# A change to a kernel

A Trainium2 kernel in Tile. Each change is traced through the code before it is run; then its result is given, and at the end why.

## The inputs

From the reference program:

~~~python
D_MODEL = 2048
BATCH = 1
SEQ = 256
DEPTH = 1
MEM_LEN = 256
HEAD_DIM = 128
MOBA_HEADS = 8
MOBA_BLOCK = 256
MOBA_TOPK = 3
MOBA_Q_CHUNK = 16
DIL_CONFIGS = ((128, 1), (512, 4), (2048, 16))
DIL_HEADS_PER_GROUP = 4
MEM_HEADS = 4
MEM_HEAD_DIM = 256
ROPE_THETA = 10000.0
RMS_EPS = 1e-6
NEG = -1e30
N_BRANCH = 3
W_A = MOBA_HEADS * HEAD_DIM
W_B_QKV = len(DIL_CONFIGS) * DIL_HEADS_PER_GROUP * HEAD_DIM
W_B_OUT = DIL_HEADS_PER_GROUP * HEAD_DIM
W_M = MEM_HEADS * MEM_HEAD_DIM
IN_SPLITS = (W_A, W_A, W_A, W_A, W_B_QKV, W_B_QKV, W_B_QKV, W_B_OUT, W_M, W_M, N_BRANCH * D_MODEL)
IN_WIDTH = sum(IN_SPLITS)
D_MIX = D_MODEL
D_LRU = D_MIX // 2
D_RET = D_MIX - D_LRU
LRU_BLOCKS = 8
LRU_BLOCK_W = D_LRU // LRU_BLOCKS
CONV_W = 4
LRU_C = 8.0
RET_HEADS = 8
RET_HD = D_RET // RET_HEADS
CHUNK = 128
ROPE_BASE = 10000.0
D_FF = ((8 * D_MODEL + 3 * 256 - 1) // (3 * 256)) * 256
EPS = 1e-6
D_IN = 2 * D_LRU + 4 * D_RET
_drawn_inputs = setup_inputs
def setup_inputs(seed=0):
    out = dict(first_inputs(seed))
    for name, value in second_inputs(seed + 1).items():
        if name != "x":
            out[name + "_2"] = value
    return out
def setup_inputs(seed=0):
    import zlib
    import numpy as np
    out = dict(_drawn_inputs(seed))
    spreads = {}
    factors = {'norm_in_g': 4.155,
     'norm_mem_g': 8.0,
     'ln1_w_2': 2.993,
     'conv_b_2': 9.186,
     'gate_a_b_2': 64.0,
     'gate_x_b_2': 64.0,
     'ret_gn_w_2': 6.805,
     'ln2_w_2': 3.998,
     'final_norm_w_2': 7.622}
    for name, (base, spread) in spreads.items():
        noise = np.random.default_rng([zlib.crc32(name.encode()), seed]).standard_normal(out[name].shape)
        drawn = base * np.exp(spread * noise) if base else spread * noise
        out[name] = __import__('jax').numpy.asarray(drawn.astype(out[name].dtype))
    for name, factor in factors.items():
        out[name] = (out[name] * factor).astype(out[name].dtype)
    return out
~~~

## The kernel

This version passes the check below.

~~~python
from collections import deque
from contextlib import ExitStack
import numpy as np
import concourse.bass as bass
import concourse.tile as tile
from concourse import mybir
from concourse._compat import with_exitstack
F32 = mybir.dt.float32
F32R = mybir.dt.float32r
AF = mybir.ActivationFunctionType
ALU = mybir.AluOpType
AX = mybir.AxisListType
P = 128
S = 256
D = 2048
NT = 2
KD = D // P
NCH = 4
EPS = 1e-6
DFF = 5632
NSLOT = 28
PC = {}
_o = 0
for _n, _w in (("gmem", 16), ("gin", 16), ("gfin", 16), ("ln1", 16), ("ln2", 16), ("convw", 32),
               ("convb", 8), ("ba", 8), ("bx", 8), ("lam", 8), ("gn", 8)):
    PC[_n] = (_o, _w)
    _o += _w
NPAR = _o
CC = {}
_o = 0
for _n, _w in (("ident", 128), ("mask", 768), ("cos", 128), ("sin", 128)):
    CC[_n] = (_o, _w)
    _o += _w
NCONST = _o
@with_exitstack
def two_blocks(ctx: ExitStack, tc: tile.TileContext, x, xT, mem, memT, w_in, w_mem_kv, w_proj_a,
               w_proj_b, w_proj_m, w_out, w_in2, gaw, gxw, w_out2, w_gate, w_up, w_down,
               params, gfin_row, wfin_row, consts, decay, out):
    nc = tc.nc
    cp = ctx.enter_context(tc.tile_pool(name="cp", bufs=1))
    wp = ctx.enter_context(tc.tile_pool(name="wp", bufs=4))
    sp = ctx.enter_context(tc.tile_pool(name="sp", bufs=NSLOT))
    tp = ctx.enter_context(tc.tile_pool(name="tp", bufs=2))
    mmp = ctx.enter_context(tc.tile_pool(name="mmp", bufs=4, space=bass.MemoryType.PSUM))
    scp = ctx.enter_context(tc.tile_pool(name="scp", bufs=1, space=bass.MemoryType.PSUM))
    trp = ctx.enter_context(tc.tile_pool(name="trp", bufs=2, space=bass.MemoryType.PSUM))
    V = nc.vector
    A = nc.scalar
    def slot(shape, name, dt=F32):
        return sp.tile(shape, dt, tag="s4", name=name)
    def w512(name, shape=(P, 512)):
        return tp.tile(list(shape), F32, tag="w512", name=name, bufs=5)
    def small(shape, name, bufs=2):
        return tp.tile(shape, F32, tag=name, name=name, bufs=bufs)
    def f32(ap):
        return ap.bitcast(F32)
    urgent = deque()
    queue = deque()
    done = set()
    def later(key, *pieces, q=queue):
        for i, p in enumerate(pieces):
            q.append((key if i == len(pieces) - 1 else None, p))
    def soon(key, *pieces):
        later(key, *pieces, q=urgent)
    def pause():
        pass
    def issue():
        key, piece = (urgent or queue).popleft()
        piece()
        if key is not None:
            done.add(key)
    def need(key):
        while key not in done:
            issue()
    par = cp.tile([P, NPAR], F32, name="par")
    nc.sync.dma_start(par, params)
    cst = cp.tile([P, NCONST], F32, name="cst")
    ident = cst[:, 0:P]
    mask = cst[:, CC["mask"][0]:CC["mask"][0] + 768].rearrange("p (a b) -> p a b", a=2)
    causal = mask[:, 1, 0:P]
    cosT = cst[:, CC["cos"][0]:CC["cos"][0] + 128].rearrange("p (t d) -> p t d", t=2)
    sinT = cst[:, CC["sin"][0]:CC["sin"][0] + 128].rearrange("p (t d) -> p t d", t=2)
    mhalf = cp.tile([P, 8], F32, name="mhalf")
    V.memset(mhalf, -0.5)
    def pc(name, i=0, n=1):
        o = PC[name][0] + i
        return par[:, o:o + n]
    class Lhs:
        def __init__(self):
            self.chunks = []
        def add(self, name):
            hi = slot([P, 4, S], name + "h", F32R)
            lo = slot([P, 4, S], name + "l", F32R)
            key = f"{name}#{len(done)}#{len(queue)}#{len(urgent)}#{len(self.chunks)}"
            self.chunks.append((hi, lo, key))
            return self.chunks[-1]
        def __call__(self, kt):
            hi, lo, key = self.chunks[kt // 4]
            need(key)
            return hi[:, kt % 4], lo[:, kt % 4]
    def gemm(name, w, r0, nk, col0, lhs, fine=False, tail=False, rate=1):
        ps = [mmp.tile([P, 512], F32, tag="mm", name=name) for _ in range(NT)]
        n_tail = 8 if tail else 0
        held = []
        def products(kt, t, hi, lo):
            xh, xl = lhs(kt)
            c = slice(t * P, (t + 1) * P)
            nc.tensor.matmul(ps[t], xh[:, c], hi, start=(kt == 0), stop=False)
            nc.tensor.matmul(ps[t], xh[:, c], lo, start=False, stop=False)
            nc.tensor.matmul(ps[t], xl[:, c], hi, start=False, stop=(kt == nk - 1))
        for g in range(0, nk, 4):
            n4 = min(4, nk - g)
            raw = wp.tile([P, 4, 512], F32, tag="raw", name="raw", bufs=3)
            cuts = (0, 1, 2, 4) if fine and g == 0 else (0, n4)
            if fine and g:
                lhs(g)
            for a, b in zip(cuts, cuts[1:]):
                if fine and g == 0:
                    lhs.fetch(0, a, b)
                nc.sync.dma_start(
                    raw[:, a:b],
                    w[r0 + (g + a) * P:r0 + (g + b) * P, col0:col0 + 512].rearrange("(k p) n -> p k n", p=P))
            for h in range(0, n4, 2):
                hi = wp.tile([P, 2, 512], F32R, tag="hi", name="hi")
                lo = wp.tile([P, 2, 512], F32R, tag="lo", name="lo")
                cuts = (0, 1, 2) if fine and g + h == 0 else (0, 2)
                for a, b in zip(cuts, cuts[1:]):
                    A.activation(hi[:, a:b], raw[:, h + a:h + b], AF.Copy)
                    V.tensor_tensor(out=lo[:, a:b], in0=raw[:, h + a:h + b], in1=f32(hi[:, a:b]), op=ALU.subtract)
                for k in range(2):
                    kt = g + h + k
                    if kt >= nk - n_tail:
                        held.append((kt, hi[:, k], lo[:, k]))
                        continue
                    for t in range(NT):
                        products(kt, t, hi[:, k], lo[:, k])
                for _ in range(rate):
                    if urgent or queue:
                        issue()
        for t in range(NT):
            for kt, hi, lo in held:
                products(kt, t, hi, lo)
        return ps
    def square_sum(src, acc):
        junk = w512("junk")
        A.activation(junk, src, AF.Square, accum_out=acc)
    def rstd_from(ss, name, r=None):
        n = ss.shape[1]
        v = small([P, n], name + "v", 1)
        V.reduce_sum(v, ss, axis=AX.X)
        V.tensor_scalar(out=v, in0=v, scalar1=1.0 / D, scalar2=EPS, op0=ALU.mult, op1=ALU.add)
        if r is None:
            r = cp.tile([P, n], F32, name=name)
        nc.gpsimd.tensor_tensor(out=r, in0=v, in1=mhalf[:, 0:n], op=ALU.pow)
        return r
    def half_of(r, name):
        h = cp.tile([P, NT], F32, name=name)
        V.tensor_scalar(out=h, in0=r, scalar1=0.5, scalar2=None, op0=ALU.mult)
        return h
    def split(hi, lo, src, gain=None):
        if gain is None:
            A.activation(hi, src, AF.Copy)
            V.tensor_tensor(out=lo, in0=src, in1=f32(hi), op=ALU.subtract)
        else:
            A.activation(hi, src, AF.Copy, scale=gain)
            V.scalar_tensor_tensor(out=lo, in0=src, scalar=gain, in1=f32(hi), op0=ALU.mult, op1=ALU.subtract)
    def flat(ap):
        return ap.rearrange("p k s -> p (k s)")
    def transposed(name, blocks):
        ps = trp.tile([P, 512], F32, tag="tr", name=name)
        for i, b in enumerate(blocks):
            nc.tensor.transpose(ps[:, i * P:(i + 1) * P], b, ident)
        return ps
    def next_lhs(lhs, name, src, gains=None, gain=None):
        hi, lo, key = lhs.add(name)
        def piece(k2):
            ty = transposed("trm", [src[:, t, (2 * k2 + k) * P:(2 * k2 + k + 1) * P]
                                    for k in range(2) for t in range(NT)])
            d = slice(2 * k2, 2 * k2 + 2)
            if gains is None:
                split(flat(hi[:, d]), flat(lo[:, d]), ty, gain)
            else:
                for k in range(2):
                    n = 2 * k2 + k
                    split(hi[:, n], lo[:, n], ty[:, k * S:(k + 1) * S], gains[:, n:n + 1])
        soon(key, lambda: piece(0), lambda: piece(1))
    def load_T(src, gname, nm, apart=False):
        lhs = Lhs()
        raws = {}
        def fetch(c, a=0, b=4):
            if c not in raws:
                raws[c] = slot([P, 4, S], nm + "raw")
            nc.sync.dma_start(raws[c][:, a:b],
                              src[c * 512 + a * P:c * 512 + b * P].rearrange("(k p) s -> p k s", p=P))
        lhs.fetch = fetch
        for c in range(NCH):
            hi, lo, key = lhs.add(f"{nm}{c}")
            def piece(c=c, hi=hi, lo=lo):
                if c or not apart:
                    fetch(c)
                for k in range(4):
                    split(hi[:, k], lo[:, k], raws[c][:, k], pc(gname, 4 * c + k))
            later(key, piece)
        return lhs
    def token_stats(src, nm, key, r, hr):
        ss = small([P, NT, NCH], nm + "ss", 1)
        def piece(c):
            t_ = slot([P, NT, 512], nm + "tok")
            nc.sync.dma_start(t_, src.rearrange("(t p) d -> p t d", p=P)[:, :, c * 512:(c + 1) * 512])
            for t in range(NT):
                square_sum(t_[:, t], ss[:, t, c:c + 1])
        def last():
            rstd_from(ss, nm + "r", r)
            if hr is not None:
                V.tensor_scalar(out=hr, in0=r, scalar1=0.5, scalar2=None, op0=ALU.mult)
        later(key, *[lambda c=c: piece(c) for c in range(NCH)], last)
    def evac_T(ps, r, dst):
        for t in range(NT):
            tmp = w512("ev")
            A.activation(tmp, ps[t], AF.Copy, scale=r[:, t:t + 1])
            def piece(t=t, tmp=tmp):
                tr = transposed("trq", [tmp[:, i * P:(i + 1) * P] for i in range(4)])
                A.activation(dst[:, :, t * P:(t + 1) * P], tr.rearrange("p (k c) -> p k c", k=4), AF.Copy)
            soon(None, piece)
    def evac_v(ps, r, name):
        dst = slot([P, NT, 512], name)
        for t in range(NT):
            A.activation(dst[:, t], ps[t], AF.Copy, scale=r[:, t:t + 1])
        return dst
    def evac_silu(ps, hr, name):
        dst = slot([P, NT, 512], name)
        for t in range(NT):
            th = w512("th")
            A.activation(th, ps[t], AF.Tanh, scale=hr[:, t:t + 1])
            V.scalar_tensor_tensor(out=dst[:, t], in0=th, scalar=1.0, in1=ps[t], op0=ALU.add, op1=ALU.mult)
        return dst
    def rope_tables(r, nm):
        cs = cp.tile([P, NT, 64], F32, name=nm + "c", tag="ropec")
        sn = cp.tile([P, NT, 64], F32, name=nm + "s", tag="ropes")
        for t in range(NT):
            V.tensor_scalar(out=cs[:, t], in0=cosT[:, t], scalar1=r[:, t:t + 1], scalar2=None, op0=ALU.mult)
            V.tensor_scalar(out=sn[:, t], in0=sinT[:, t], scalar1=r[:, t:t + 1], scalar2=None, op0=ALU.mult)
        return cs, sn
    def evac_rope(ps, tables, name):
        cs, sn = tables
        dst = slot([P, 4, S], name)
        for t in range(NT):
            src = ps[t].rearrange("p (h e d) -> p h e d", h=4, e=2)
            a = w512("ra", (P, 4, 2, 64))
            b = w512("rb", (P, 4, 2, 64))
            ct = cs[:, t].unsqueeze(1).unsqueeze(1).to_broadcast([P, 4, 2, 64])
            st = sn[:, t].unsqueeze(1).to_broadcast([P, 4, 64])
            V.tensor_tensor(out=a, in0=src, in1=ct, op=ALU.mult)
            V.tensor_tensor(out=b[:, :, 0], in0=src[:, :, 1], in1=st, op=ALU.mult)
            V.tensor_tensor(out=b[:, :, 1], in0=src[:, :, 0], in1=st, op=ALU.mult)
            V.tensor_tensor(out=a[:, :, 0], in0=a[:, :, 0], in1=b[:, :, 0], op=ALU.subtract)
            V.tensor_tensor(out=a[:, :, 1], in0=a[:, :, 1], in1=b[:, :, 1], op=ALU.add)
            def piece(t=t, a=a):
                tr = transposed("trq", [a[:, i].rearrange("p e d -> p (e d)") for i in range(4)])
                A.activation(dst[:, :, t * P:(t + 1) * P], tr.rearrange("p (k c) -> p k c", k=4), AF.Copy)
            soon(None, piece)
        return dst
    def prob_tile(name):
        return tp.tile([P, 768], F32, tag="prob", name=name)
    def pt_tile(name):
        return tp.tile([P, 768], F32, tag="pt", name=name)
    def inverse(l, hr, shape, name):
        rl = small(shape, name)
        V.reciprocal(rl, l)
        if len(shape) == 2:
            V.tensor_tensor(out=rl, in0=rl, in1=hr, op=ALU.mult)
        else:
            V.tensor_tensor(out=rl, in0=rl, in1=hr.unsqueeze(1).to_broadcast(shape), op=ALU.mult)
        return rl
    r_mem = cp.tile([P, NT], F32, name="r_mem")
    r_x = cp.tile([P, NT], F32, name="r_x")
    hr_x = cp.tile([P, NT], F32, name="hr_x")
    lm = load_T(memT, "gmem", "mn", apart=True)
    later(None, lambda: nc.sync.dma_start(cst, consts))
    mkT, mv, qmT, zm = [], [], [], []
    pm = [gemm("mk", w_mem_kv, 0, KD, 0, lm, fine=True)]
    token_stats(mem, "mem", "r_mem", r_mem, None)
    pm.append(gemm("mk", w_mem_kv, 0, KD, 512, lm))
    need("r_mem")
    for c in range(2):
        mkT.append(slot([P, 4, S], "mkT"))
        evac_T(pm[c], r_mem, mkT[c])
    lx = load_T(xT, "gin", "hn")
    token_stats(x, "x", "r_x", r_x, hr_x)
    for c in range(2):
        mv.append(evac_v(gemm("mv", w_mem_kv, 0, KD, 1024 + c * 512, lm), r_mem, "mv"))
    for c in range(2):
        ps = gemm("qm", w_in, 0, KD, 9216 + c * 512, lx)
        need("r_x")
        qmT.append(slot([P, 4, S], "qmT"))
        evac_T(ps, r_x, qmT[c])
    for c in range(2):
        zm.append(evac_silu(gemm("zm", w_in, 0, KD, 10240 + c * 512, lx), hr_x, "zm"))
    tabs = rope_tables(r_x, "rx")
    def mem_attention(lhs, c):
        scale = 256.0 ** -0.5
        hi, lo, key = lhs.add(f"ym{c}")
        st = {}
        def scores():
            sc = scp.tile([P, 2, NT, S], F32, tag="sc", name="scm")
            for i in range(2):
                for t in range(NT):
                    for k in range(2):
                        nc.tensor.matmul(sc[:, i, t], qmT[c][:, 2 * i + k, t * P:(t + 1) * P],
                                         mkT[c][:, 2 * i + k], start=(k == 0), stop=(k == 1))
            mx = small([P, 2, NT], "mx")
            V.reduce_max(mx, sc, axis=AX.X)
            nb = small([P, 2, NT], "nb")
            V.tensor_scalar(out=nb, in0=mx, scalar1=-scale, scalar2=None, op0=ALU.mult)
            l = small([P, 2, NT], "l")
            pr = tp.tile([P, 2, NT, S], F32, tag="prob", name="probm")
            for i in range(2):
                for t in range(NT):
                    A.activation(pr[:, i, t], sc[:, i, t], AF.Exp, scale=scale, bias=nb[:, i, t:t + 1],
                                 accum_out=l[:, i, t:t + 1])
            st["pr"] = pr
            st["rl"] = inverse(l, hr_x, [P, 2, NT], "rl")
        def turn(i):
            pr = st["pr"]
            tr = transposed("trp", [pr[:, i, t, m * P:(m + 1) * P] for m in range(2) for t in range(NT)])
            pt = pt_tile("ptm")
            A.activation(pt[:, 0:512], tr, AF.Copy)
            st["pt"] = pt
        def values(i):
            pt, rl = st["pt"], st["rl"]
            o = trp.tile([P, NT, S], F32, tag="tr", name="om")
            for t in range(NT):
                for m in range(2):
                    nc.tensor.matmul(o[:, t], pt[:, m * S + t * P:m * S + (t + 1) * P],
                                     mv[c][:, m, i * S:(i + 1) * S], start=(m == 0), stop=(m == 1))
            y = w512("ym", (P, NT, S))
            for t in range(NT):
                V.scalar_tensor_tensor(out=y[:, t], in0=o[:, t], scalar=rl[:, i, t:t + 1],
                                       in1=zm[c][:, t, i * S:(i + 1) * S], op0=ALU.mult, op1=ALU.mult)
            st["y"] = y
        def finish(i):
            y = st["y"]
            ty = transposed("trm", [y[:, t, k * P:(k + 1) * P] for k in range(2) for t in range(NT)])
            d = slice(2 * i, 2 * i + 2)
            split(flat(hi[:, d]), flat(lo[:, d]), ty)
        later(None, scores)
        for i in range(2):
            later(key if i else None, lambda i=i: turn(i), lambda i=i: values(i), lambda i=i: finish(i))
    ym = Lhs()
    for c in range(2):
        mem_attention(ym, c)
    qa, ka, va, za = [], [], [], []
    for c in range(2):
        qa.append(evac_rope(gemm("qa", w_in, 0, KD, c * 512, lx), tabs, "qaT"))
        ka.append(evac_rope(gemm("ka", w_in, 0, KD, 1024 + c * 512, lx), tabs, "kaT"))
        va.append(evac_v(gemm("va", w_in, 0, KD, 2048 + c * 512, lx), r_x, "va"))
    for c in range(2):
        za.append(evac_silu(gemm("za", w_in, 0, KD, 3072 + c * 512, lx), hr_x, "za"))
    def causal_attention(hi, lo, c, hp, key):
        scale = 128.0 ** -0.5
        st = {}
        def scores():
            sc = scp.tile([P, 2, 512], F32, tag="sc", name="sca")
            for i in range(2):
                h = 2 * hp + i
                nc.tensor.matmul(sc[:, i, 0:P], qa[c][:, h, 0:P], ka[c][:, h, 0:P], start=True, stop=True)
                nc.tensor.matmul(sc[:, i, P:3 * P], qa[c][:, h, P:S], ka[c][:, h, :], start=True, stop=True)
            for i in range(2):
                for b in (0, 2):
                    blk = sc[:, i, b * P:(b + 1) * P]
                    V.tensor_tensor(out=blk, in0=blk, in1=causal, op=ALU.add)
            mx = small([P, 2, NT], "mx")
            V.reduce_max(mx[:, :, 0], sc[:, :, 0:P], axis=AX.X)
            V.reduce_max(mx[:, :, 1], sc[:, :, P:3 * P], axis=AX.X)
            nb = small([P, 2, NT], "nb")
            V.tensor_scalar(out=nb, in0=mx, scalar1=-scale, scalar2=None, op0=ALU.mult)
            l = small([P, 2, NT], "l")
            pr = prob_tile("proba")
            for i in range(2):
                for t, (b, e) in enumerate(((0, P), (P, 3 * P))):
                    A.activation(pr[:, i * 384 + b:i * 384 + e], sc[:, i, b:e], AF.Exp, scale=scale,
                                 bias=nb[:, i, t:t + 1], accum_out=l[:, i, t:t + 1])
            st["pr"] = pr
            st["rl"] = inverse(l, hr_x, [P, 2, NT], "rl")
            st["pt"] = pt_tile("pta")
        def turn(i):
            pr, pt = st["pr"], st["pt"]
            tr = transposed("trp", [pr[:, i * 384 + b * P:i * 384 + (b + 1) * P] for b in range(3)])
            A.activation(pt[:, i * 384:(i + 1) * 384], tr[:, 0:384], AF.Copy)
        def values():
            pt, rl = st["pt"], st["rl"]
            o = trp.tile([P, 2, NT, P], F32, tag="tr", name="oa")
            for i in range(2):
                hc = slice((2 * hp + i) * P, (2 * hp + i + 1) * P)
                pb = pt[:, i * 384:(i + 1) * 384]
                nc.tensor.matmul(o[:, i, 0], pb[:, 0:P], va[c][:, 0, hc], start=True, stop=True)
                nc.tensor.matmul(o[:, i, 1], pb[:, P:2 * P], va[c][:, 0, hc], start=True, stop=False)
                nc.tensor.matmul(o[:, i, 1], pb[:, 2 * P:3 * P], va[c][:, 1, hc], start=False, stop=True)
            y = w512("ya", (P, 2, NT, P))
            for i in range(2):
                h = 2 * hp + i
                for t in range(NT):
                    V.scalar_tensor_tensor(out=y[:, i, t], in0=o[:, i, t], scalar=rl[:, i, t:t + 1],
                                           in1=za[c][:, t, h * P:(h + 1) * P], op0=ALU.mult, op1=ALU.mult)
            st["y"] = y
        def finish():
            y = st["y"]
            ty = transposed("trm", [y[:, i, t] for i in range(2) for t in range(NT)])
            d = slice(2 * hp, 2 * hp + 2)
            split(flat(hi[:, d]), flat(lo[:, d]), ty)
        later(key, scores, lambda: turn(0), lambda: turn(1), values, finish)
    ya = Lhs()
    for c in range(2):
        hi, lo, key = ya.add(f"ya{c}")
        for hp in range(2):
            causal_attention(hi, lo, c, hp, key if hp else None)
    merged = [slot([P, NT, 512], f"mg{c}") for c in range(NCH)]
    def branch(gcol, w_proj, nk, lhs, first):
        for c in range(NCH):
            pg = gemm("gate", w_in, 0, KD, 11264 + gcol * D + c * 512, lx)
            th = tp.tile([P, NT, 512], F32, tag="thg", name="thg", bufs=1)
            for t in range(NT):
                A.activation(th[:, t], pg[t], AF.Tanh, scale=hr_x[:, t:t + 1])
            pp = gemm("proj", w_proj, 0, nk, c * 512, lhs)
            for t in range(NT):
                if first:
                    V.scalar_tensor_tensor(out=merged[c][:, t], in0=th[:, t], scalar=1.0, in1=pp[t],
                                           op0=ALU.add, op1=ALU.mult)
                else:
                    tmp = w512("br")
                    V.scalar_tensor_tensor(out=tmp, in0=th[:, t], scalar=1.0, in1=pp[t],
                                           op0=ALU.add, op1=ALU.mult)
                    V.tensor_tensor(out=merged[c][:, t], in0=merged[c][:, t], in1=tmp, op=ALU.add)
            yield c
    for _ in branch(2, w_proj_m, 8, ym, True):
        pass
    qb, kb, vb = [], [], []
    for g in range(3):
        qb.append(evac_rope(gemm("qb", w_in, 0, KD, 4096 + g * 512, lx), tabs, "qbT"))
        kb.append(evac_rope(gemm("kb", w_in, 0, KD, 5632 + g * 512, lx), tabs, "kbT"))
        vb.append(evac_v(gemm("vb", w_in, 0, KD, 7168 + g * 512, lx), r_x, "vb"))
    zb = evac_silu(gemm("zb", w_in, 0, KD, 8704, lx), hr_x, "zb")
    def dilated_attention(hi, lo, j, key):
        scale = 128.0 ** -0.5
        st = {}
        pts = [None, None]
        def scores(t):
            if t == 0:
                st["l"] = small([P, NT], "lb")
            sc = scp.tile([P, 2, 512], F32, tag="sc", name="scb")
            for k in range(t + 1):
                d = k + 1 - t
                for g in range(3):
                    nc.tensor.matmul(sc[:, d, g * P:(g + 1) * P], qb[g][:, j, t * P:(t + 1) * P],
                                     kb[g][:, j, k * P:(k + 1) * P], start=True, stop=True)
            b = 1 - t
            for d in range(b, 2):
                V.tensor_tensor(out=sc[:, d, 0:384], in0=sc[:, d, 0:384], in1=mask[:, d], op=ALU.add)
            mx = small([P, 2], "mxb")
            V.reduce_max(mx[:, b:2], sc[:, b:2, 0:384], axis=AX.X)
            if t:
                V.tensor_tensor(out=mx[:, 1:2], in0=mx[:, 0:1], in1=mx[:, 1:2], op=ALU.max)
            nb = small([P, 1], "nbb")
            V.tensor_scalar(out=nb, in0=mx[:, 1:2], scalar1=-scale, scalar2=None, op0=ALU.mult)
            pr = prob_tile("probb")
            A.activation(pr[:, b * 384:768].rearrange("p (a b) -> p a b", b=384), sc[:, b:2, 0:384], AF.Exp,
                         scale=scale, bias=nb, accum_out=st["l"][:, t:t + 1])
            st["pr"] = pr
            pts[t] = pt_tile("ptb")
        def turn(t, d):
            pr, pt = st["pr"], pts[t]
            tr = transposed("trp", [pr[:, d * 384 + g * P:d * 384 + (g + 1) * P] for g in range(3)])
            A.activation(pt[:, d * 384:(d + 1) * 384], tr[:, 0:384], AF.Copy)
        def values():
            rl = inverse(st["l"], hr_x, [P, NT], "rlb")
            o = trp.tile([P, 512], F32, tag="tr", name="ob")
            for t in range(NT):
                mm = [(k + 1 - t, g, k) for k in range(t + 1) for g in range(3)]
                for n, (d, g, k) in enumerate(mm):
                    nc.tensor.matmul(o[:, t * P:(t + 1) * P], pts[t][:, d * 384 + g * P:d * 384 + (g + 1) * P],
                                     vb[g][:, k, j * P:(j + 1) * P], start=(n == 0), stop=(n == len(mm) - 1))
            y = w512("yb", (P, NT, 256))
            for t in range(NT):
                V.scalar_tensor_tensor(out=y[:, t, 0:P], in0=o[:, t * P:(t + 1) * P], scalar=rl[:, t:t + 1],
                                       in1=zb[:, t, j * P:(j + 1) * P], op0=ALU.mult, op1=ALU.mult)
            st["y"] = y
        def finish():
            y = st["y"]
            ty = transposed("trm", [y[:, t, 0:P] for t in range(NT)])
            split(hi[:, j], lo[:, j], ty[:, 0:S])
        later(key, lambda: scores(0), lambda: turn(0, 1), lambda: scores(1), lambda: turn(1, 0),
              lambda: turn(1, 1), values, finish)
    yb = Lhs()
    hi, lo, key = yb.add("yb")
    for j in range(4):
        dilated_attention(hi, lo, j, key if j == 3 else None)
    for _ in branch(0, w_proj_a, 8, ya, False):
        pass
    mg = Lhs()
    for c in branch(1, w_proj_b, 4, yb, False):
        next_lhs(mg, f"mgT{c}", merged[c], gain=0.5)
    gg = cp.tile([P, 16], F32, name="gg")
    V.tensor_tensor(out=gg, in0=pc("gfin", 0, 16), in1=pc("ln1", 0, 16), op=ALU.mult)
    x1 = []
    lu = Lhs()
    ss1 = small([P, NT, NCH], "ss1", 1)
    ss2 = small([P, NT, NCH], "ss2", 1)
    for c in range(NCH):
        xr = slot([P, NT, 512], "xres")
        nc.sync.dma_start(xr, x.rearrange("(t p) d -> p t d", p=P)[:, :, c * 512:(c + 1) * 512])
        gf = w512("gfb")
        nc.sync.dma_start(gf, gfin_row[:, c * 512:(c + 1) * 512].to_broadcast([P, 512]))
        ps = gemm("wo", w_out, 0, KD, c * 512, mg)
        x1c = slot([P, NT, 512], f"x1{c}")
        for t in range(NT):
            V.tensor_tensor(out=x1c[:, t], in0=ps[t], in1=xr[:, t], op=ALU.add)
        next_lhs(lu, f"u{c}", x1c, gains=gg[:, 4 * c:4 * c + 4])
        def piece(c=c, x1c=x1c, gf=gf):
            for t in range(NT):
                square_sum(x1c[:, t], ss1[:, t, c:c + 1])
                V.tensor_tensor(out=x1c[:, t], in0=x1c[:, t], in1=gf, op=ALU.mult)
                square_sum(x1c[:, t], ss2[:, t, c:c + 1])
        later(f"x1s{c}", piece)
        x1.append(x1c)
    r1 = cp.tile([P, NT], F32, name="r1")
    rr = cp.tile([P, NT], F32, name="rr")
    hrr = cp.tile([P, NT], F32, name="hrr")
    def between():
        rstd_from(ss1, "r1", r1)
        v2 = small([P, NT], "v2", 1)
        V.reduce_sum(v2, ss2, axis=AX.X)
        V.tensor_tensor(out=v2, in0=v2, in1=r1, op=ALU.mult)
        V.tensor_tensor(out=v2, in0=v2, in1=r1, op=ALU.mult)
        V.tensor_scalar(out=v2, in0=v2, scalar1=1.0 / D, scalar2=EPS, op0=ALU.mult, op1=ALU.add)
        r2 = small([P, NT], "r2", 1)
        nc.gpsimd.tensor_tensor(out=r2, in0=v2, in1=mhalf[:, 0:NT], op=ALU.pow)
        V.tensor_tensor(out=rr, in0=r1, in1=r2, op=ALU.mult)
        V.tensor_scalar(out=hrr, in0=rr, scalar1=0.5, scalar2=None, op0=ALU.mult)
    later("rr", between)
    c8 = cp.tile([P, 8], F32, name="c8")
    nc8 = cp.tile([P, 8], F32, name="nc8")
    nba = cp.tile([P, 8], F32, name="nba")
    hbx = cp.tile([P, 8], F32, name="hbx")
    wa = slot([P, 8, P], "wa")
    wx = slot([P, 8, P], "wx")
    def lru_params():
        nc.sync.dma_start(wa, gaw.rearrange("n c d -> c n d"))
        nc.sync.dma_start(wx, gxw.rearrange("n c d -> c n d"))
        lam = pc("lam", 0, 8)
        e_ = cp.tile([P, 8], F32, name="lam_e")
        V.scalar_tensor_tensor(out=e_, in0=lam, scalar=-1.0, in1=lam, op0=ALU.mult, op1=ALU.max)
        A.activation(e_, e_, AF.Exp, scale=-1.0)
        den = cp.tile([P, 8], F32, name="lam_d")
        V.tensor_scalar(out=den, in0=e_, scalar1=2.0, scalar2=None, op0=ALU.add)
        V.reciprocal(den, den)
        z_ = cp.tile([P, 8], F32, name="lam_z")
        V.tensor_tensor(out=z_, in0=e_, in1=den, op=ALU.mult)
        z2 = cp.tile([P, 8], F32, name="lam_z2")
        V.tensor_tensor(out=z2, in0=z_, in1=z_, op=ALU.mult)
        pl = cp.tile([P, 8], F32, name="lam_p")
        V.tensor_scalar(out=pl, in0=z2, scalar1=1.0 / 17.0, scalar2=None, op0=ALU.mult)
        for k in range(7, 0, -1):
            V.scalar_tensor_tensor(out=pl, in0=pl, scalar=1.0 / (2 * k + 1), in1=z2, op0=ALU.add, op1=ALU.mult)
        V.scalar_tensor_tensor(out=pl, in0=pl, scalar=1.0, in1=z_, op0=ALU.add, op1=ALU.mult)
        mn = cp.tile([P, 8], F32, name="lam_m")
        V.tensor_scalar(out=mn, in0=lam, scalar1=0.0, scalar2=8.0, op0=ALU.min, op1=ALU.mult)
        V.scalar_tensor_tensor(out=c8, in0=pl, scalar=-16.0, in1=mn, op0=ALU.mult, op1=ALU.add)
        V.tensor_scalar(out=nc8, in0=c8, scalar1=-1.0, scalar2=None, op0=ALU.mult)
        V.tensor_scalar(out=nba, in0=pc("ba", 0, 8), scalar1=-1.0, scalar2=None, op0=ALU.mult)
        V.tensor_scalar(out=hbx, in0=pc("bx", 0, 8), scalar1=0.5, scalar2=None, op0=ALU.mult)
    def lru(ps, c):
        u = slot([P, 4, S], f"lu{c}")
        a = slot([P, 4, S], f"la{c}")
        q = slot([P, 4, S], f"lq{c}")
        tk = []
        for t in range(NT):
            tmp = w512("ev")
            A.activation(tmp, ps[t], AF.Copy, scale=rr[:, t:t + 1])
            tk.append(tmp)
        def conv(k2):
            tr = transposed("trc", [tk[t][:, (2 * k2 + k) * P:(2 * k2 + k + 1) * P]
                                    for k in range(2) for t in range(NT)])
            for k in range(2):
                n = 2 * k2 + k
                b = 4 * c + n
                xs = tr[:, k * S:(k + 1) * S]
                V.tensor_scalar(out=u[:, n], in0=xs, scalar1=pc("convw", 24 + b), scalar2=pc("convb", b),
                                op0=ALU.mult, op1=ALU.add)
                for s in range(1, 4):
                    V.scalar_tensor_tensor(out=u[:, n, s:S], in0=xs[:, 0:S - s], scalar=pc("convw", (3 - s) * 8 + b),
                                           in1=u[:, n, s:S], op0=ALU.mult, op1=ALU.add)
        def gates(n):
            b = 4 * c + n
            pg = trp.tile([P, 2, S], F32, tag="tr", name="pg")
            nc.tensor.matmul(pg[:, 0], wa[:, b], u[:, n], start=True, stop=True)
            nc.tensor.matmul(pg[:, 1], wx[:, b], u[:, n], start=True, stop=True)
            r_ = tp.tile([P, S], F32, tag="lr", name="lr")
            A.activation(r_, pg[:, 0], AF.Exp, scale=-1.0, bias=nba[:, b:b + 1])
            i_ = w512("li", (P, S))
            A.activation(i_, pg[:, 1], AF.Tanh, scale=0.5, bias=hbx[:, b:b + 1])
            V.tensor_scalar(out=r_, in0=r_, scalar1=1.0, scalar2=None, op0=ALU.add)
            V.reciprocal(r_, r_)
            V.scalar_tensor_tensor(out=u[:, n], in0=i_, scalar=1.0, in1=u[:, n], op0=ALU.add, op1=ALU.mult)
            def decays():
                A.activation(a[:, n], r_, AF.Exp, scale=c8[:, b:b + 1])
                A.activation(r_, r_, AF.Tanh, scale=nc8[:, b:b + 1])
                V.tensor_tensor(out=q[:, n], in0=a[:, n], in1=a[:, n], op=ALU.mult)
                V.scalar_tensor_tensor(out=q[:, n], in0=q[:, n], scalar=1.0, in1=r_, op0=ALU.add, op1=ALU.mult)
            queue.extendleft(((None, pause), (None, decays), (None, pause)))
        def root():
            A.activation(q, q, AF.Sqrt)
        def scan(n):
            V.tensor_tensor(out=q[:, n], in0=q[:, n], in1=u[:, n], op=ALU.mult)
            V.tensor_tensor_scan(out=u[:, n], data0=a[:, n], data1=q[:, n], initial=0.0, op0=ALU.mult, op1=ALU.add)
        later(f"lru{c}", lambda: conv(0), pause, lambda: conv(1), pause, *[lambda n=n: gates(n) for n in range(4)], root,
              *[lambda n=n: scan(n) for n in range(4)])
        return u
    later("lrup", lru_params)
    hl = []
    for c in range(2):
        ps = gemm("lx", w_in2, 0, KD, c * 512, lu)
        need("rr")
        hl.append(lru(ps, c))
    dec = slot([P, 4, S], "dec0"), slot([P, 4, S], "dec1")
    for i in range(2):
        nc.gpsimd.dma_start(dec[i], decay[:, 4 * i:4 * i + 4])
    tabs2 = rope_tables(rr, "rr")
    on = []
    def retention(c):
        onc = slot([P, NT, 512], f"on{c}")
        for hp in range(2):
            st = {}
            def scores(hp=hp, st=st):
                sT = prob_tile("sret")
                sc = scp.tile([P, 2, 512], F32, tag="sc", name="scr")
                for i in range(2):
                    h = 2 * hp + i
                    nc.tensor.matmul(sc[:, i, 0:S], rk[c][:, h, 0:P], rq[c][:, h, :], start=True, stop=True)
                    nc.tensor.matmul(sc[:, i, S:S + P], rk[c][:, h, P:S], rq[c][:, h, P:S], start=True, stop=True)
                for i in range(2):
                    h = 2 * hp + i
                    V.tensor_tensor(out=sT[:, i * 384:i * 384 + S], in0=sc[:, i, 0:S], in1=dec[c][:, h], op=ALU.mult)
                    V.tensor_tensor(out=sT[:, i * 384 + S:(i + 1) * 384], in0=sc[:, i, S:S + P],
                                    in1=dec[c][:, h, 0:P], op=ALU.mult)
                st["s"] = sT
            def values(hp=hp, st=st):
                sT = st["s"]
                o = trp.tile([P, 2, NT, P], F32, tag="tr", name="or")
                for i in range(2):
                    hc = slice((2 * hp + i) * P, (2 * hp + i + 1) * P)
                    s_ = sT[:, i * 384:(i + 1) * 384]
                    nc.tensor.matmul(o[:, i, 0], s_[:, 0:P], rv[c][:, 0, hc], start=True, stop=True)
                    nc.tensor.matmul(o[:, i, 1], s_[:, P:S], rv[c][:, 0, hc], start=True, stop=False)
                    nc.tensor.matmul(o[:, i, 1], s_[:, S:S + P], rv[c][:, 1, hc], start=False, stop=True)
                bs = small([P, 4, 6], "bn")
                mvv = small([P, 4, 2], "mvv")
                for i in range(2):
                    for t in range(NT):
                        V.bn_stats(bs[:, 2 * i + t], o[:, i, t])
                        V.bn_aggr(mvv[:, 2 * i + t], bs[:, 2 * i + t])
                rs = small([P, 4], "rs")
                V.tensor_scalar(out=rs, in0=mvv[:, :, 1], scalar1=EPS, scalar2=None, op0=ALU.add)
                nc.gpsimd.tensor_tensor(out=rs, in0=rs, in1=mhalf[:, 0:4], op=ALU.pow)
                V.tensor_tensor(out=rs.rearrange("p (i t) -> p i t", i=2), in0=rs.rearrange("p (i t) -> p i t", i=2),
                                in1=hrr.unsqueeze(1).to_broadcast([P, 2, NT]), op=ALU.mult)
                for i in range(2):
                    h = 2 * hp + i
                    for t in range(NT):
                        V.tensor_scalar(out=onc[:, t, h * P:(h + 1) * P], in0=o[:, i, t],
                                        scalar1=mvv[:, 2 * i + t, 0:1], scalar2=rs[:, 2 * i + t:2 * i + t + 1],
                                        op0=ALU.subtract, op1=ALU.mult)
            later(f"on{c}" if hp else None, scores, pause, values)
        return onc
    rq, rk, rv = [], [], []
    for c in range(2):
        rq.append(evac_rope(gemm("rq", w_in2, 0, KD, 2048 + c * 512, lu), tabs2, "rqT"))
        rk.append(evac_rope(gemm("rk", w_in2, 0, KD, 3072 + c * 512, lu), tabs2, "rkT"))
        rv.append(evac_v(gemm("rv", w_in2, 0, KD, 4096 + c * 512, lu), rr, "rv"))
        on.append(retention(c))
    y2 = Lhs()
    GC = 0.7978845608028654
    def gelu_branch(c):
        ps = gemm("lg", w_in2, 0, KD, 1024 + c * 512, lu)
        gl = slot([P, NT, 512], "gl")
        for t in range(NT):
            g = gl[:, t]
            A.activation(g, ps[t], AF.Copy, scale=rr[:, t:t + 1])
            g2 = w512("g2")
            A.activation(g2, ps[t], AF.Square, scale=rr[:, t:t + 1])
            V.tensor_scalar(out=g2, in0=g2, scalar1=0.044715, scalar2=1.0, op0=ALU.mult, op1=ALU.add)
            V.tensor_tensor(out=g2, in0=g2, in1=g, op=ALU.mult)
            A.activation(g2, g2, AF.Tanh, scale=GC)
            V.scalar_tensor_tensor(out=g, in0=g2, scalar=1.0, in1=g, op0=ALU.add, op1=ALU.mult)
        hi, lo, key = y2.add(f"yl{c}")
        def piece(k2):
            need(f"lru{c}")
            ty = transposed("trm", [gl[:, t, (2 * k2 + k) * P:(2 * k2 + k + 1) * P]
                                    for k in range(2) for t in range(NT)])
            d = slice(2 * k2, 2 * k2 + 2)
            y = w512("yl")
            V.scalar_tensor_tensor(out=y, in0=flat(hl[c][:, d]), scalar=0.25, in1=ty, op0=ALU.mult, op1=ALU.mult)
            split(flat(hi[:, d]), flat(lo[:, d]), y)
        later(key, lambda: piece(0), lambda: piece(1))
    for c in range(2):
        gelu_branch(c)
    for c in range(2):
        sz = evac_silu(gemm("rg", w_in2, 0, KD, 5120 + c * 512, lu), hrr, "rsz")
        need(f"on{c}")
        for t in range(NT):
            V.tensor_tensor(out=sz[:, t], in0=sz[:, t], in1=on[c][:, t], op=ALU.mult)
        next_lhs(y2, f"yr{c}", sz, gains=pc("gn", 4 * c, 4))
    h1 = x1
    lu2 = Lhs()
    ss3 = small([P, NT, NCH], "ss3", 1)
    for c in range(NCH):
        ps = gemm("wo2", w_out2, 0, KD, c * 512, y2)
        for t in range(NT):
            V.scalar_tensor_tensor(out=h1[c][:, t], in0=h1[c][:, t], scalar=r1[:, t:t + 1], in1=ps[t],
                                   op0=ALU.mult, op1=ALU.add)
        next_lhs(lu2, f"u2{c}", h1[c], gains=pc("ln2", 4 * c, 4))
        def piece(c=c):
            for t in range(NT):
                square_sum(h1[c][:, t], ss3[:, t, c:c + 1])
        later(f"h1s{c}", piece)
    r3 = cp.tile([P, NT], F32, name="r3")
    hr3 = cp.tile([P, NT], F32, name="hr3")
    hr33 = cp.tile([P, NT], F32, name="hr33")
    def r3_piece():
        rstd_from(ss3, "r3", r3)
        V.tensor_scalar(out=hr3, in0=r3, scalar1=0.5, scalar2=None, op0=ALU.mult)
        V.tensor_tensor(out=hr33, in0=hr3, in1=r3, op=ALU.mult)
    later("r3", r3_piece)
    parts = ((0, 4), (4, 4), (8, 3))
    ss4 = [small([P, 1, NCH], f"ss4{t}", 1) for t in range(NT)]
    ot = out.rearrange("(t p) d -> p t d", p=P)
    def finish_tile(t, r4):
        for c in range(NCH):
            if c % 2:
                V.tensor_scalar(out=h1[c][:, t], in0=h1[c][:, t], scalar1=r4, scalar2=None, op0=ALU.mult)
            else:
                A.activation(h1[c][:, t], h1[c][:, t], AF.Copy, scale=r4)
            (nc.sync if c % 2 else nc.scalar).dma_start(ot[:, t, c * 512:(c + 1) * 512], h1[c][:, t])
    for f0, nf in parts:
        ff = Lhs()
        for f in range(f0, f0 + nf):
            pg = gemm("fg", w_gate, 0, KD, f * 512, lu2)
            need("r3")
            sg = tp.tile([P, NT, 512], F32, tag="thg", name="sg", bufs=1)
            for t in range(NT):
                th = w512("th")
                A.activation(th, pg[t], AF.Tanh, scale=hr3[:, t:t + 1])
                V.scalar_tensor_tensor(out=sg[:, t], in0=th, scalar=1.0, in1=pg[t], op0=ALU.add, op1=ALU.mult)
            pu = gemm("fu", w_up, 0, KD, f * 512, lu2)
            for t in range(NT):
                V.scalar_tensor_tensor(out=sg[:, t], in0=pu[t], scalar=hr33[:, t:t + 1], in1=sg[:, t],
                                       op0=ALU.mult, op1=ALU.mult)
            next_lhs(ff, f"ff{f}", sg)
        final = f0 + nf == 11
        for c in range(NCH):
            if final:
                fw = w512("fwb")
                nc.gpsimd.dma_start(fw, wfin_row[:, c * 512:(c + 1) * 512].to_broadcast([P, 512]))
            ps = gemm("fd", w_down, f0 * 512, 4 * nf, c * 512, ff, tail=(final and c == NCH - 1))
            for t in range(NT):
                V.tensor_tensor(out=h1[c][:, t], in0=h1[c][:, t], in1=ps[t], op=ALU.add)
                if final:
                    square_sum(h1[c][:, t], ss4[t][:, 0, c:c + 1])
                    if c == NCH - 1:
                        r4 = rstd_from(ss4[t], f"r4{t}")
                    V.tensor_tensor(out=h1[c][:, t], in0=h1[c][:, t], in1=fw, op=ALU.mult)
                    if c == NCH - 1:
                        finish_tile(t, r4)
    assert not queue and not urgent
def _constants():
    f = np.float32
    c = np.zeros((P, NCONST), f)
    c[:, 0:P] = np.eye(P, dtype=f)
    i = np.arange(P)[:, None]
    j = np.arange(P)[None, :]
    neg = f(-1e30)
    m = np.zeros((P, 2, 3, P), f)
    m[:, 0, 0] = np.where(j >= i, 0, neg)
    m[:, 1, 0] = np.where(j <= i, 0, neg)
    for g, d in ((1, 4), (2, 16)):
        res = (i - j) % d == 0
        m[:, 0, g] = np.where(res, 0, neg)
        m[:, 1, g] = np.where(res & (j <= i), 0, neg)
    c[:, CC["mask"][0]:CC["mask"][0] + 768] = m.reshape(P, 768)
    inv = f(10000.0) ** (-np.arange(64, dtype=f) / f(64))
    ang = (np.arange(S, dtype=f)[:, None] * inv[None, :]).astype(f)
    for name, fn in (("cos", np.cos), ("sin", np.sin)):
        c[:, CC[name][0]:CC[name][0] + 128] = fn(ang).astype(f).reshape(2, P, 64).transpose(1, 0, 2).reshape(P, 128)
    h = np.arange(8, dtype=np.float64)
    lg = np.log1p(-np.exp2(-5.0 - h))
    dlt = (np.arange(S)[None, :] - np.arange(P)[:, None]).astype(np.float64)
    dec = np.where(dlt[:, None, :] >= 0, np.exp(lg[None, :, None] * np.maximum(dlt, 0)[:, None, :]), 0.0) * (128.0 ** -0.5)
    return c, np.ascontiguousarray(dec.astype(f))
_OUTS = [((1, 256, 2048), 'float32')]
def kernel(**inputs):
    import concourse.bacc as _bacc
    from concourse.bass_utils import run_bass_kernel_spmd as _run
    a = {k: np.asarray(v) for k, v in inputs.items()}
    def cols(v):
        return v.reshape(-1, P).T
    params = np.concatenate([
        cols(a["norm_mem_g"]), cols(a["norm_in_g"]), cols(a["norm_final_g"]), cols(a["ln1_w_2"]), cols(a["ln2_w_2"]),
        cols(a["conv_w_2"]), cols(a["conv_b_2"]), cols(a["gate_a_b_2"]), cols(a["gate_x_b_2"]),
        cols(a["lru_lambda_2"]), cols(a["ret_gn_w_2"])], axis=1)
    consts, decay = _constants()
    x2, m2 = a["x"][0], a["mem"][0]
    ins = {
        "x": x2, "xT": x2.T, "mem": m2, "memT": m2.T, "w_in": a["w_in"][0], "w_mem_kv": a["w_mem_kv"][0],
        "w_proj_a": a["w_proj_a"][0], "w_proj_b": a["w_proj_b"][0], "w_proj_m": a["w_proj_m"][0],
        "w_out": a["w_out"][0], "w_in2": a["w_in_2"][0], "gaw": a["gate_a_w_2"][0], "gxw": a["gate_x_w_2"][0],
        "w_out2": a["w_out_2"][0], "w_gate": a["w_ffn_gate_2"][0], "w_up": a["w_ffn_up_2"][0],
        "w_down": a["w_ffn_down_2"][0], "params": params, "gfin_row": a["norm_final_g"].reshape(1, D),
        "wfin_row": a["final_norm_w_2"].reshape(1, D), "consts": consts, "decay": decay,
    }
    nc = _bacc.Bacc("TRN2", target_bir_lowering=False, num_devices=1)
    arrays, args = {}, []
    for name, v in ins.items():
        v = np.ascontiguousarray(v)
        arrays[f"in_{name}_dram"] = v
        args.append(nc.dram_tensor(f"in_{name}_dram", v.shape, mybir.dt.from_np(v.dtype), kind="ExternalInput").ap())
    o = nc.dram_tensor("out_0_dram", (S, D), F32, kind="ExternalOutput").ap()
    with tile.TileContext(nc) as tc:
        two_blocks(tc, *args, o)
    r = _run(nc, [arrays], core_ids=[0])
    return r.results[0]["out_0_dram"].reshape(1, S, D)
~~~

## The check

Each version is built for the chip and then run in the instruction-level simulator with its race detector on. The run must end, and the outputs must be finite and agree with the reference within bounds. A version can fail by a data race, a semaphore race, a deadlock, NaN or inf, wrong values, a read of memory that it has not written, or a refusal by the build. The simulator fills memory that was never written with NaN and refuses most reads of bytes that still belong to an earlier tile. Tile gives a tile its slot at its first write; tiles of one tag take their slots in the order in which the code first writes them, while other ready work may be reordered; a deadlock over slots is found when the kernel is built.

## Change 1, to the kernel above

~~~diff
--- before.py
+++ after.py
@@ -18,7 +18,7 @@
 NCH = 4
 EPS = 1e-6
 DFF = 5632
-NSLOT = 28
+NSLOT = 26
 PC = {}
 _o = 0
 for _n, _w in (("gmem", 16), ("gin", 16), ("gfin", 16), ("ln1", 16), ("ln2", 16), ("convw", 32),
@@ -623,7 +623,7 @@
         hl.append(lru(ps, c))
     dec = slot([P, 4, S], "dec0"), slot([P, 4, S], "dec1")
     for i in range(2):
-        nc.gpsimd.dma_start(dec[i], decay[:, 4 * i:4 * i + 4])
+        nc.sync.dma_start(dec[i], decay[:, 4 * i:4 * i + 4])
     tabs2 = rope_tables(rr, "rr")
     on = []
     def retention(c):
@@ -759,7 +759,7 @@
         for c in range(NCH):
             if final:
                 fw = w512("fwb")
-                nc.gpsimd.dma_start(fw, wfin_row[:, c * 512:(c + 1) * 512].to_broadcast([P, 512]))
+                nc.sync.dma_start(fw, wfin_row[:, c * 512:(c + 1) * 512].to_broadcast([P, 512]))
             ps = gemm("fd", w_down, f0 * 512, 4 * nf, c * 512, ff, tail=(final and c == NCH - 1))
             for t in range(NT):
                 V.tensor_tensor(out=h1[c][:, t], in0=h1[c][:, t], in1=ps[t], op=ALU.add)
~~~

### Trace

1. The diff, hunk by hunk.
 - `NSLOT = 28` becomes 26: pool `sp`, single tag `s4`, two fewer slots of 4 KiB per partition. Every `slot(...)` tile uses it.
 - The `dec[i]` load moves from `nc.gpsimd` to `nc.sync`: two `s4` tiles, DRAM `decay`.
 - The `fw` load moves from `nc.gpsimd` to `nc.sync`: a `w512` tile, broadcast source `wfin_row`.

2. The two DMA moves: is either illegal on the SP queue? Both are F32 to F32, with no cast and no accumulate, and the Trainium skill reserves those two features for the GpSimd path. The destinations keep dim 0 as the partitions, and a source may repeat. Tile generates the completion waits. Both moves close.

3. Slot count, memory phase. `lm` holds 4 chunks of hi and lo, so 8. `mkT` is 2, `lx` 8, `mv` 2: 20, plus `raw` and `tok` transients that drain through their splits and square sums. After the `mv` products `lm` goes. Then `lx` 8, `mkT` 2, `mv` 2, `qmT` 2, `zm` 2 make 16. Fits.

4. Memory attention. It queues 14 pieces, and each 16-step gemm issues 8. The `qa` gemm for c=0 takes 8; the `ka` gemm takes 2 urgent rope pieces and the last 6. With `ym` 4 and `qa[0]` the live count is at most 21, and the 8 tiles of `mkT`, `mv`, `qmT` and `zm` go. After `za`: `lx` 8, `ym` 4, `qa`/`ka`/`va`/`za` 8 = 20. Fits.

5. Causal attention during `branch(2, ...)`: 20 pieces. The first gate takes 8, the first proj (nk=8) takes 4, the second gate takes 8. Chunk `ya0` brings 22; c=0's four operands then go, giving 18; `merged[0]` makes 19; `ya1` makes 21, and four more go, giving 17. The three other `merged` tiles make 20, and `ym` leaves after the last proj: 16, that is `lx` 8, `ya` 4, `merged` 4.

6. Dilated operands: `qb`, `kb`, `vb` add 9, giving 25, and `zb` makes 26. All slots are now taken. Next first writes: `split(hi[:, j], lo[:, j], ty[:, 0:S])` into `yb`'s hi and lo, the 27th and 28th tiles. The total of 28 equals the old constant.

7. Question: can one of the 26 be released before `yb` is written? `lx` is read by gates through `branch(1, ...)`. `merged` is read to the end of that branch. `ya` is last read by the c=3 projection of `branch(0, w_proj_a, 8, ya, False)`. `qb`, `kb`, `vb` and `zb` are read through j=3. So only `ya` could go early, if its projections can overtake the blocked split.

8. Can they? In `branch(0)`, the first gate issues all 7 pieces of j=0 and `scores(0)` of j=1; the first proj issues j=1's next 4; the second gate issues j=1's `values` and `finish` and six pieces of j=2, through `values`. j=0's `ty` holds one of the two `tr` PSUM buffers until its split runs, and that split has no slot. j=1 can proceed through the other buffer, but its `finish` leaves its own `ty` there, waiting for the same `yb` tiles. Both `tr` buffers are now held, so j=2's `turn` has no buffer and its `y = w512("yb", ...)` is never written.

9. Does the projection path depend on that? `tmp = w512("br")` for c=1 comes after j=2's `y` in the code, and tiles of one tag are first written in code order. So c=1's `tmp` waits, its `pp` keeps two of four `mm` buffers, and its `th` (tag `thg`, `bufs=1`) stays live. The c=2 gate takes the other two `mm` buffers, but its Tanh cannot get `thg`. The c=2 projection has no PSUM, so the c=3 projection never runs and `ya` is not released.

10. The cycle: `yb` slot → `ya` release → c=3 projection → c=1 `tmp` → j=2 `y` → `tr` buffer → split of j=0 → `yb` slot. Reordering ready work does not break it, since each link is a capacity or a tag order.

11. Weighing: the DMA moves are harmless, and the smaller pool reduces space. The slot cycle is met at the first `finish` of dilated attention and does not depend on timing. The forecast is a deadlock over slots, found when the kernel is built.

Verdict before the run: it deadlocks (chance of passing: 3 in 100).

### Result

The version deadlocked.

~~~text
DeadlockException: Deadlock detected!
Tile ybh_5442 (needed by I-5630, InstActivation from kernel.py::162) is waiting for a slot of tag 's4' of pool 'sp' (bufs=26); all of that tag's slots are held by hn0h_454, hn0l_455, hn1h_456, hn1l_457, hn2h_458, hn2l_459, hn3h_460, hn3l_461, kbT_4187, kbT_4658, kbT_5129, mg0_2816, mg1_2817, mg2_2818, mg3_2819, qbT_4022, qbT_4493, qbT_4964, vb_4352, vb_4823, vb_5294, ya0h_2812, ya0l_2813, ya1h_2814, ya1l_2815, zb_5435.
Tile trp_5876 (needed by I-5877, InstMatmult from kernel.py::172) is waiting for a slot of tag 'tr' of pool 'trp' (bufs=2); all of that tag's slots are held by trm_5627, trm_5824.
Tile probb_6046 (needed by I-6047, InstActivation from kernel.py::466) is waiting for a slot of tag 'prob' of pool 'tp' (bufs=2); all of that tag's slots are held by probb_5857, probb_5913.
Tile scb_6088 (needed by I-6089, InstMatmult from kernel.py::454) is waiting for a slot of tag 'sc' of pool 'scp' (bufs=1); all of that tag's slots are held by scb_6037.
Tile thg_6280 (needed by I-6281, InstActivation from kernel.py::423) is waiting for a slot of tag 'thg' (without tag= or offset=, a tile's tag is its name) of pool 'tp' (bufs=1); all of that tag's slots are held by thg_5992.
Tile proj_6283 (needed by I-6291, InstMatmult from kernel.py::108) is waiting for a slot of tag 'mm' of pool 'mmp' (bufs=4); all of that tag's slots are held by gate_6111, gate_6112, proj_5995, proj_5996.
Tile hi_6363 (needed by I-6365, InstActivation from kernel.py::128) is waiting for a slot of tag 'hi' (without tag= or offset=, a tile's tag is its name) of pool 'wp' (bufs=4); all of that tag's slots are held by hi_6287, hi_6303, hi_6321, hi_6337.
Tile raw_6463 (needed by I-6464, InstDMACopy from kernel.py::120) is waiting for a slot of tag 'raw' (without tag= or offset=, a tile's tag is its name) of pool 'wp' (bufs=3); all of that tag's slots are held by raw_6361, raw_6395, raw_6429.
[cut]
~~~

## Trying a fix

Steps 6 to 10 found this fault. The message confirms it: `ybh_5442` waits on `s4` with `bufs=26`, four holders being `ya0h` to `ya1l`; `trm_5627` and `trm_5824` hold `tr`. A repair must release `ya` before the dilated operands, keeping 26. The printed message is cut.

~~~diff
--- before.py
+++ after.py
@@ -435,4 +435,6 @@
     for _ in branch(2, w_proj_m, 8, ym, True):
         pass
+    for _ in branch(0, w_proj_a, 8, ya, False):
+        pass
     qb, kb, vb = [], [], []
     for g in range(3):
@@ -495,6 +497,4 @@
     for j in range(4):
         dilated_attention(hi, lo, j, key if j == 3 else None)
-    for _ in branch(0, w_proj_a, 8, ya, False):
-        pass
     mg = Lhs()
     for c in branch(1, w_proj_b, 4, yb, False):
~~~

`branch(0, ...)` now ends before `qbT` is written, so `ya` goes: `lx` 8, `merged` 4, operands 10 and `yb` 2 make 24. The sums keep their order. The dilated pieces now issue in the first `branch(1, ...)` gate and, through `need`, inside its projection; they use no `mm` buffer. The fault may hide a later one: retention peaks near 25, at `rkT` for c=1. That margin is thin but sufficient, so a pass is likely. Chance of passing: 88 in 100.

The patched version passed the check.

The run confirms that the patched version builds and passes with 26 slots and both DMA moves in place; it was not run on a chip. The patch cures the fault. The try asked for more than is needed: it is enough that `ya` is released before `yb` is first written, so by the count of 26 `branch(0, ...)` could also stand between `zb` and the `dilated_attention` calls; that order was not run. The patch gives up the overlap of the dilated pieces with `branch(0, ...)`: eight pieces now issue in the first `branch(1, ...)` gate and the other 20 inside the projection that follows it. The run did not print the forecast's live counts, so they remain reckoned from the code.

## Why change 1 failed

The deciding rule is Tile's: tiles of one tag are first written in code order, and a slot frees only after the last use of the tile that holds it. Before the change, `NSLOT = 28` protected these lines, since the 26 live tiles and both `yb` tiles fitted exactly. With 26 slots, two of the held tiles have to be freed before both `yb` tiles can be written, and of those held only the `ya` tiles can go early.

On a chip. The build stops while the instructions are being ordered, so no program exists and nothing reaches a chip.

The trace in hindsight. The forecast was right. Steps 6 to 9 decided it, and they hold. The message confirms the 26 holders, both `tr` holders, the `thg` wait and the full `mm` buffers. The `w512` link in step 9 rests on the code order within that tag and is not printed: the visible lines name no `w512` wait, and the message is cut. The patched version keeps both DMA moves and passes, which supports step 2.

To carry over. When a shared tag's `bufs` is lowered, count the live tiles at the fullest phase and add the first writes that come while those tiles are held; if the sum exceeds `bufs`, ask whether the last readers of enough held tiles can run before the blocked write, following the slots of the other tags, in SBUF and PSUM, and the code order within each tag.
